# Expert weights of the mixture-of-experts stage: host layouts, transfers and matmul loops reorganised by contraction chunk

A Trainium2 kernel in Tile, reviewed for correctness before it was run.

## The reference

~~~python
import math
import jax, jax.numpy as jnp
from jax import lax
import numpy as np
D_MODEL = 1024
BATCH = 1
SEQ = 256
DEPTH = 2
HEAD_DIM = 64
ROPE_THETA = 10000.0
BLOCK_Q = 128
NEG_INF = -1e30
NORM_EPS = 1e-6
DA_HEADS = 4
DA_QK = DA_HEADS * 2 * HEAD_DIM
DA_V = DA_HEADS * 2 * HEAD_DIM
GRID_W = 64
NA_HEADS = 4
NA_WIDTH = NA_HEADS * HEAD_DIM
NA_WIN_ROWS = 8
NA_WIN_COLS = 16
DIL_CONFIGS = ((128, 1), (512, 4), (2048, 16))
DIL_GROUPS = 3
DIL_HEADS = 4
DIL_WIDTH = DIL_GROUPS * DIL_HEADS * HEAD_DIM
DIL_OUT = DIL_HEADS * HEAD_DIM
N_BRANCHES = 3
IN_SIZES = (DA_QK, DA_QK, DA_V, NA_WIDTH, NA_WIDTH, NA_WIDTH,
            DIL_WIDTH, DIL_WIDTH, DIL_WIDTH, N_BRANCHES * D_MODEL)
IN_WIDTH = 2 * DA_QK + DA_V + 3 * NA_WIDTH + 3 * DIL_WIDTH + N_BRANCHES * D_MODEL
N_GROUPS = 4
EXPERTS_PER_GROUP = 8
N_EXPERTS = N_GROUPS * EXPERTS_PER_GROUP
TOP_K_FINE = 2
EXPERT_HIDDEN = 512
MOE_BLOCK = 128
kernel_name = 'hybrid_diff_na_dilated_hmoe_adaln'
def rms_norm(x, g):
    xf = x.astype(jnp.float32)
    y = xf * lax.rsqrt(jnp.mean(xf * xf, axis=-1, keepdims=True) + NORM_EPS)
    return (y * g.astype(jnp.float32)).astype(x.dtype)
def rotary_tables(seq, dim, dtype):
    inv = 1.0 / (ROPE_THETA ** (jnp.arange(0, dim, 2, dtype=jnp.float32) / dim))
    ang = jnp.arange(seq, dtype=jnp.float32)[:, None] * inv[None, :]
    ang = jnp.concatenate([ang, ang], axis=-1)
    return jnp.cos(ang).astype(dtype), jnp.sin(ang).astype(dtype)
def apply_rotary(x, cos, sin):
    x1, x2 = jnp.split(x, 2, axis=-1)
    return x * cos + jnp.concatenate([-x2, x1], axis=-1) * sin
def diff_attention(q, k, v, lam_params, subln_g, lam_init, cos, sin):
    B, S, _ = q.shape
    H, dh = DA_HEADS, HEAD_DIM
    q = apply_rotary(q.reshape(B, S, H, 2, dh).transpose(0, 2, 3, 1, 4), cos, sin)
    k = apply_rotary(k.reshape(B, S, H, 2, dh).transpose(0, 2, 3, 1, 4), cos, sin)
    v = v.reshape(B, S, H, 2 * dh).transpose(0, 2, 1, 3)
    lp = lam_params.astype(jnp.float32)
    lam = jnp.exp(jnp.sum(lp[0] * lp[1])) - jnp.exp(jnp.sum(lp[2] * lp[3])) + lam_init
    nblk = S // BLOCK_Q
    qblocks = q.reshape(B, H, 2, nblk, BLOCK_Q, dh).transpose(3, 0, 1, 2, 4, 5)
    scale = HEAD_DIM ** -0.5
    def block(qi):
        s = jnp.einsum('bhmqd,bhmkd->bhmqk', qi, k).astype(jnp.float32) * scale
        p = jax.nn.softmax(s, axis=-1)
        a = p[:, :, 0] - lam * p[:, :, 1]
        return jnp.einsum('bhqk,bhkd->bhqd', a.astype(v.dtype), v)
    o = lax.map(block, qblocks)
    o = o.transpose(1, 0, 3, 2, 4).reshape(B, S, H, 2 * dh)
    o = rms_norm(o, subln_g) * (1.0 - lam_init)
    return o.reshape(B, S, H * 2 * dh)
def neighbourhood_attention(q, k, v, rpb):
    B, S, _ = q.shape
    H, dh = NA_HEADS, HEAD_DIM
    rows = S // GRID_W
    kh = min(NA_WIN_ROWS, rows)
    kw = NA_WIN_COLS
    L = kh * kw
    r = jnp.arange(rows)
    cq = jnp.arange(GRID_W)
    key_rows = jnp.clip(r - kh // 2, 0, rows - kh)[:, None] + jnp.arange(kh)[None, :]
    key_cols = jnp.clip(cq - kw // 2, 0, GRID_W - kw)[:, None] + jnp.arange(kw)[None, :]
    kidx = (key_rows[:, None, :, None] * GRID_W + key_cols[None, :, None, :]).reshape(rows, GRID_W, L)
    br = key_rows - r[:, None] + (NA_WIN_ROWS - 1)
    bc = key_cols - cq[:, None] + (NA_WIN_COLS - 1)
    bias = rpb[:, br[:, None, :, None], bc[None, :, None, :]]
    bias = bias.reshape(H, rows, GRID_W, L).transpose(1, 0, 2, 3).astype(jnp.float32)
    qr = q.reshape(B, rows, GRID_W, H, dh).transpose(1, 0, 3, 2, 4)
    kt = k.reshape(B, S, H, dh).transpose(0, 2, 1, 3)
    vt = v.reshape(B, S, H, dh).transpose(0, 2, 1, 3)
    scale = HEAD_DIM ** -0.5
    def row_block(args):
        qi, idx, bi = args
        kg = kt[:, :, idx]
        vg = vt[:, :, idx]
        s = jnp.einsum('bhqd,bhqld->bhql', qi, kg).astype(jnp.float32) * scale + bi
        p = jax.nn.softmax(s, axis=-1).astype(vg.dtype)
        return jnp.einsum('bhql,bhqld->bhqd', p, vg)
    o = lax.map(row_block, (qr, kidx, bias))
    return o.transpose(1, 0, 3, 2, 4).reshape(B, S, H * dh)
def dilated_group(q, k, v, window, dilation):
    B, H, S, dh = q.shape
    n_side = window // 2 // dilation
    offs = dilation * jnp.arange(-n_side, n_side + 1)
    nblk = S // BLOCK_Q
    qblocks = q.reshape(B, H, nblk, BLOCK_Q, dh).transpose(2, 0, 1, 3, 4)
    tblocks = jnp.arange(S).reshape(nblk, BLOCK_Q)
    scale = HEAD_DIM ** -0.5
    def block(args):
        qi, t = args
        pos = t[:, None] + offs[None, :]
        valid = (pos >= 0) & (pos < S)
        pos = jnp.clip(pos, 0, S - 1)
        kk = k[:, :, pos]
        vv = v[:, :, pos]
        s = jnp.einsum('bhqd,bhqld->bhql', qi, kk).astype(jnp.float32) * scale
        s = jnp.where(valid, s, NEG_INF)
        lse = jax.nn.logsumexp(s, axis=-1)
        p = jnp.exp(s - lse[..., None])
        return jnp.einsum('bhql,bhqld->bhqd', p.astype(vv.dtype), vv), lse
    o, lse = lax.map(block, (qblocks, tblocks))
    o = o.transpose(1, 2, 0, 3, 4).reshape(B, H, S, dh)
    lse = lse.transpose(1, 2, 0, 3).reshape(B, H, S)
    return o, lse
def dilated_attention(q, k, v, cos, sin):
    B, S, _ = q.shape
    G, H, dh = DIL_GROUPS, DIL_HEADS, HEAD_DIM
    q = apply_rotary(q.reshape(B, S, G, H, dh).transpose(2, 0, 3, 1, 4), cos, sin)
    k = apply_rotary(k.reshape(B, S, G, H, dh).transpose(2, 0, 3, 1, 4), cos, sin)
    v = v.reshape(B, S, G, H, dh).transpose(2, 0, 3, 1, 4)
    outs, lses = [], []
    for g, (window, dilation) in enumerate(DIL_CONFIGS):
        o, lse = dilated_group(q[g], k[g], v[g], window, dilation)
        outs.append(o)
        lses.append(lse)
    alpha = jax.nn.softmax(jnp.stack(lses, axis=0), axis=0)
    o = jnp.sum(alpha[..., None].astype(v.dtype) * jnp.stack(outs, axis=0), axis=0)
    return o.transpose(0, 2, 1, 3).reshape(B, S, H * dh)
def hybrid_mixer(h, w_in, da_lam, da_subln_g, lam_init, na_rpb, w_proj_a, w_proj_n, w_proj_d, w_out, cos, sin):
    z = h @ w_in
    splits = np.cumsum(IN_SIZES)[:-1].tolist()
    q_a, k_a, v_a, q_n, k_n, v_n, q_d, k_d, v_d, gates = jnp.split(z, splits, axis=-1)
    o_a = diff_attention(q_a, k_a, v_a, da_lam, da_subln_g, lam_init, cos, sin)
    o_n = neighbourhood_attention(q_n, k_n, v_n, na_rpb)
    o_d = dilated_attention(q_d, k_d, v_d, cos, sin)
    g_a, g_n, g_d = jnp.split(jax.nn.sigmoid(gates), N_BRANCHES, axis=-1)
    merged = g_a * (o_a @ w_proj_a) + g_n * (o_n @ w_proj_n) + g_d * (o_d @ w_proj_d)
    return merged @ w_out
def grouped_swiglu(xt, expert, weight, w1, w3, w2):
    N, D = xt.shape
    A = N * TOP_K_FINE
    flat_e = expert.reshape(-1)
    flat_w = weight.reshape(-1)
    order = jnp.argsort(flat_e)
    sorted_e = flat_e[order]
    tok = order // TOP_K_FINE
    sizes = jnp.bincount(flat_e, length=N_EXPERTS)
    padded = ((sizes + MOE_BLOCK - 1) // MOE_BLOCK) * MOE_BLOCK
    seg_start = jnp.cumsum(sizes) - sizes
    pad_end = jnp.cumsum(padded)
    pad_start = pad_end - padded
    dest = pad_start[sorted_e] + (jnp.arange(A) - seg_start[sorted_e])
    n_blocks = A // MOE_BLOCK + N_EXPERTS
    M = n_blocks * MOE_BLOCK
    slot_tok = jnp.zeros((M,), jnp.int32).at[dest].set(tok.astype(jnp.int32))
    slot_w = jnp.zeros((M,), jnp.float32).at[dest].set(flat_w[order])
    block_e = jnp.searchsorted(pad_end, jnp.arange(n_blocks) * MOE_BLOCK, side='right')
    block_e = jnp.minimum(block_e, N_EXPERTS - 1)
    xs = xt[slot_tok].reshape(n_blocks, MOE_BLOCK, D)
    def run(args):
        xb, e = args
        return (jax.nn.silu(xb @ w1[e]) * (xb @ w3[e])) @ w2[e]
    y = lax.map(run, (xs, block_e)).reshape(M, D)
    y = y * slot_w[:, None].astype(y.dtype)
    return jnp.zeros_like(xt).at[slot_tok].add(y)
def hier_moe(h, wg, bg, we, be, w1, w3, w2):
    B, S, D = h.shape
    xt = h.reshape(B * S, D)
    N = xt.shape[0]
    pg = jax.nn.softmax((xt @ wg + bg).astype(jnp.float32), axis=-1)
    pg_top, g_idx = lax.top_k(pg, 1)
    le = (xt @ we + be).astype(jnp.float32).reshape(N, N_GROUPS, EXPERTS_PER_GROUP)
    le = jnp.take_along_axis(le, g_idx[:, :, None], axis=1)[:, 0]
    pe_top, e_idx = lax.top_k(jax.nn.softmax(le, axis=-1), TOP_K_FINE)
    pe_top = pe_top / jnp.sum(pe_top, axis=-1, keepdims=True)
    weight = pg_top * pe_top
    expert = g_idx * EXPERTS_PER_GROUP + e_idx
    return grouped_swiglu(xt, expert, weight, w1, w3, w2).reshape(B, S, D)
def setup_inputs(seed: int = 0) -> dict:
    key = jax.random.key(seed)
    ks = jax.random.split(key, 24)
    f32 = jnp.float32
    D = D_MODEL
    def nrm(k, shape, scale):
        return jax.random.normal(k, shape, f32) * scale
    return {
        'x': nrm(ks[0], (BATCH, SEQ, D), 1.0),
        'c': nrm(ks[1], (BATCH, D), 1.0),
        'ada_w': nrm(ks[2], (DEPTH, D, 6 * D), 0.5 * D ** -0.5),
        'ada_b': nrm(ks[3], (DEPTH, 6 * D), 0.02),
        'mix_norm_g': 1.0 + nrm(ks[4], (DEPTH, D), 0.02),
        'ffn_norm_g': 1.0 + nrm(ks[5], (DEPTH, D), 0.02),
        'w_in': nrm(ks[6], (DEPTH, D, IN_WIDTH), D ** -0.5),
        'da_lambda': nrm(ks[7], (DEPTH, 4, HEAD_DIM), 0.1),
        'da_subln_g': 1.0 + nrm(ks[8], (DEPTH, 2 * HEAD_DIM), 0.02),
        'na_rpb': nrm(ks[9], (DEPTH, NA_HEADS, 2 * NA_WIN_ROWS - 1, 2 * NA_WIN_COLS - 1), 0.02),
        'w_proj_a': nrm(ks[10], (DEPTH, DA_V, D), DA_V ** -0.5),
        'w_proj_n': nrm(ks[11], (DEPTH, NA_WIDTH, D), NA_WIDTH ** -0.5),
        'w_proj_d': nrm(ks[12], (DEPTH, DIL_OUT, D), DIL_OUT ** -0.5),
        'w_out': nrm(ks[13], (DEPTH, D, D), D ** -0.5),
        'router_group_w': nrm(ks[14], (DEPTH, D, N_GROUPS), D ** -0.5),
        'router_group_b': nrm(ks[15], (DEPTH, N_GROUPS), 0.01),
        'router_expert_w': nrm(ks[16], (DEPTH, D, N_EXPERTS), D ** -0.5),
        'router_expert_b': nrm(ks[17], (DEPTH, N_EXPERTS), 0.01),
        'expert_w1': nrm(ks[18], (DEPTH, N_EXPERTS, D, EXPERT_HIDDEN), D ** -0.5),
        'expert_w3': nrm(ks[19], (DEPTH, N_EXPERTS, D, EXPERT_HIDDEN), D ** -0.5),
        'expert_w2': nrm(ks[20], (DEPTH, N_EXPERTS, EXPERT_HIDDEN, D), EXPERT_HIDDEN ** -0.5),
        'final_norm_g': 1.0 + nrm(ks[21], (D,), 0.02),
    }
def reference(x, c, ada_w, ada_b, mix_norm_g, ffn_norm_g, w_in, da_lambda, da_subln_g, na_rpb,
              w_proj_a, w_proj_n, w_proj_d, w_out, router_group_w, router_group_b,
              router_expert_w, router_expert_b, expert_w1, expert_w3, expert_w2, final_norm_g):
    B, S, D = x.shape
    cos, sin = rotary_tables(S, HEAD_DIM, x.dtype)
    c_act = jax.nn.silu(c)
    for l in range(DEPTH):
        mod = c_act @ ada_w[l] + ada_b[l]
        shift_m, scale_m, gate_m, shift_f, scale_f, gate_f = jnp.split(mod[:, None, :], 6, axis=-1)
        lam_init = 0.8 - 0.6 * math.exp(-0.3 * l)
        h = rms_norm(x, mix_norm_g[l]) * (1.0 + scale_m) + shift_m
        y = hybrid_mixer(h, w_in[l], da_lambda[l], da_subln_g[l], lam_init, na_rpb[l],
                         w_proj_a[l], w_proj_n[l], w_proj_d[l], w_out[l], cos, sin)
        x = x + gate_m * y
        h = rms_norm(x, ffn_norm_g[l]) * (1.0 + scale_f) + shift_f
        y = hier_moe(h, router_group_w[l], router_group_b[l], router_expert_w[l], router_expert_b[l],
                     expert_w1[l], expert_w3[l], expert_w2[l])
        x = x + gate_f * y
    return rms_norm(x, final_norm_g)
_drawn_inputs = setup_inputs
def setup_inputs(seed=0):
    import zlib
    import numpy as np
    out = dict(_drawn_inputs(seed))
    spreads = {}
    factors = {'mix_norm_g': 6.6,
     'ffn_norm_g': 3.247,
     'da_lambda': 2.686,
     'da_subln_g': 8.0,
     'na_rpb': 8.0,
     'router_group_b': 8.0,
     'router_expert_b': 5.169,
     'final_norm_g': 2.749}
    for name, (base, spread) in spreads.items():
        noise = np.random.default_rng([zlib.crc32(name.encode()), seed]).standard_normal(out[name].shape)
        drawn = base * np.exp(spread * noise) if base else spread * noise
        out[name] = __import__('jax').numpy.asarray(drawn.astype(out[name].dtype))
    for name, factor in factors.items():
        out[name] = (out[name] * factor).astype(out[name].dtype)
    return out
~~~

## The kernel before

This version passed the check below.

Parts that the change does not touch are left out, as marked.

~~~python
import math
from contextlib import ExitStack
import numpy as np
import concourse.bass as bass
import concourse.tile as tile
from concourse import mybir
from concourse.bass import ds
F32 = mybir.dt.float32
F32R = mybir.dt.float32r
BF16 = mybir.dt.bfloat16
I32 = mybir.dt.int32
U32 = mybir.dt.uint32
AF = mybir.ActivationFunctionType
OP = mybir.AluOpType
AX = mybir.AxisListType
PSUM = bass.MemoryType.PSUM
SP = mybir.EngineType.SP
P = 128
SEQ = 256
D = 1024
KD = D // P
DEPTH = 2
NE = 32
NG = 4
EPG = NE // NG
HID = 512
CAP = 32
PAIRS = 10
GE = P // CAP
NGRP = NE // GE
EPS = 1e-6
NEG = -1e30
NL = 8 + NE
C_ID, C_IOTA, C_END = 0, P, P + 40
SEGS = [
# ... lines 36 to 49 left out
class Kernel:
    def __init__(self, ctx, tc, io):
        self.ctx, self.tc, self.nc, self.io = ctx, tc, tc.nc, io
        ep = ctx.enter_context
        self.cst = ep(tc.tile_pool(name="cst", bufs=1))
        self.wk = ep(tc.tile_pool(name="wk", bufs=1))
        self.slots = ep(tc.tile_pool(name="slots", bufs=PAIRS))
        self.halves = {}
        self.pending = []
        self.dram = ep(tc.tile_pool(name="dram", bufs=1, space=bass.MemoryType.DRAM))
        self.ps = ep(tc.tile_pool(name="ps", bufs=1, space=PSUM))
    def pair(self):
        return self.slots.tile([P, 4096], F32, name="rg")
    def slot(self, of=""):
        half = self.halves.pop(of, None)
        if half is None:
# ... lines 66 to 68 left out
    def acc(self):
        return self.ps.tile([P, 512], F32, name="acc", tag="acc", bufs=4)
    def misc(self):
        return self.ps.tile([P, 512], F32, name="misc", tag="misc", bufs=3)
    def adap(self):
        return self.ps.tile([P, 512], F32, name="adap", tag="adap", bufs=1)
    def mm(self, out, lhsT, rhs, start, stop, **kw):
        return self.nc.tensor.matmul(out, lhsT, rhs, start=start, stop=stop, **kw)
    def setup(self):
        nc, io, cst = self.nc, self.io, self.cst
        self.grb = cst.tile([P, D], F32, name="grb")
        cc = self.grb[:, 512:512 + KD]
        nc.sync.dma_start(cc, io["c"])
        self.k1 = cst.tile([P, C_END], F32, name="k1")
        self.x = cst.tile([P, 2, D], F32, name="x")
        self.mcol = [cst.tile([P, 4, KD], F32, name=f"mcol{l}") for l in range(DEPTH)]
        self.gcol = [cst.tile([P, 2, KD], F32, name=f"gcol{l}") for l in range(DEPTH)]
        self.acol = [cst.tile([P, 4, KD], F32, name=f"acol{l}") for l in range(DEPTH)]
        self.rwg, self.cb = cst.tile([P, KD, NL], F32, name="rwg"), cst.tile([P, NL], F32, name="cb")
        self.ident, self.iota = self.k1[:, C_ID:C_ID + P], self.k1[:, C_IOTA:]
        self.tri = cst.tile([P, P], BF16, name="tri")
        one, one16 = cst.tile([P, 1], F32, name="one"), cst.tile([P, 1], BF16, name="one16")
# ... lines 91 to 93 left out
        sc = self.sc = cst.tile([P, KD], F32, name="sc")
# ... lines 95 to 97 left out
        self.grow = self.dram.tile([2 * DEPTH, D], F32, name="grow")
# ... lines 99 to 108 left out
    def small_loads(self, pr, lp):
        nc, io, cst = self.nc, self.io, self.cst
        self.neglam = []
        for l in range(DEPTH):
# ... lines 113 to 115 left out
            sm = cst.tile([P, 2], F32, name="lps")
            nc.vector.reduce_sum(sm, pr, axis=AX.X)
            ex = cst.tile([P, 2], F32, name="lpe")
            nc.scalar.activation(ex, sm, AF.Exp)
            nl = cst.tile([P, 1], F32, name=f"nl{l}")
# ... lines 121 to 126 left out
    SEC = {0: ("col", 0), 1: ("col", 1), 2: ("row", 0), 3: ("col", 2), 4: ("col", 3), 5: ("row", 1)}
    def ada_part(self, l, s, h):
# ... lines 129 to 137 left out
        else:
            V = nc.vector
# ... lines 140 to 170 left out
    FILL = (0, 1, 0, 3, 0, 2, 2, 3, 2, 2, 3, 2, 3, 0, 1), (0, 0, 2, 2, 2, 2, 2, 2, 1, 3, 0, 0, 0, 0, 0)
    MOVED = (2, 3, 4, 5)
# ... lines 173 to 191 left out
    def rsqrt(self, v):
        V = self.nc.vector
        w = self.cst.tile([P, 4, 2], F32, name="rsq", bufs=2)
# ... lines 195 to 207 left out
    def new_sums(self, n=2):
        self.ssq = self.cst.tile([P, 2, n + 1], F32, name=f"ssq{n}", bufs=2)
# ... lines 210 to 212 left out
    def rstd(self):
        v = self.cst.tile([P, 2], F32, name="rstd", bufs=2)
# ... lines 215 to 229 left out
    def hilo(self):
        return (self.wk.tile([P, KD, 256], F32R, name=nm, tag=tag) for nm, tag in (("hi", "w8a"), ("lo", "w8b")))
    def modulated(self, l):
# ... lines 233 to 237 left out
        R = self.acc()[:, :256]
# ... lines 239 to 252 left out
        return hi, lo
    def to_hilo(self, src, done):
        nc = self.nc
        hi, lo = self.hilo()
# ... lines 257 to 269 left out
    def split(self, w, early=False):
        nc, n = self.nc, w.shape[1]
        whi, wlo = (self.wk.tile([P, n, 1024 // n], F32R, name=f"{nm}{n}", tag=tag, bufs=2)
# ... lines 273 to 298 left out
    HOLD = 4
    AHEAD = 1
    CHAIN = 4
    PARTS = (0, 1), (1, 1), (2, 2), (4, 2), (6, 2)
# ... lines 303 to 309 left out
    @staticmethod
    def wide(banks, cs=slice(0, 512)):
        return [(banks[t], False, t, cs, True) for t in range(2)]
    def mixer(self, l, fill):
# ... lines 314 to 327 left out
        M = self.xT.rearrange("p k n -> p (k n)")
# ... lines 329 to 370 left out
        def chunk(n):
# ... lines 372 to 380 left out
            for kind, c0, wd, dst in SEGS[n]:
# ... lines 382 to 396 left out
                else:
                    evac.append(lambda z=z, kind=kind, dst=dst: place(z, kind, (qT2 if kind[1] == "q" else kT2)[dst]))
            pieces = [(k, w[k // 4][:, k % 4:k % 4 + 2]) for k in range(0, KD, 2)]
            if n == 0:
# ... lines 401 to 403 left out
        def place(z, kind, d):
            if kind[0] == "n":
                nc.scalar.mul(d, z, 0.125 if kind == "nq" else 1.0)
                return
            cos, sin = (bc(self.rope[:, i, :], 1, 2) for i in range(2))
# ... lines 409 to 428 left out
        srcs = [(0, 4), (4, 2), (6, 2)]
        for half in range(2):
            w = [self.slot().rearrange("p (k n) -> p k n", k=4) for _ in range(2)]
            for b in range(2):
                nc.sync.dma_start(w[b], io["w_proj"][l, half, b].rearrange("p (k n) -> p k n", k=4))
            for bi, (k0, nk) in enumerate(srcs):
                o = [self.acc(), self.acc()]
                self.gemm([(k, w[k // 4][:, k % 4:k % 4 + 2]) for k in range(k0, k0 + nk, 2)], hi, lo,
                          self.flipped(o[0], 0) + self.flipped(o[1], 256))
                for i in range(2):
                    g, m = ga[4 * bi + 2 * half + i], tok[half][:, 512 * i:512 * (i + 1)]
                    nc.vector.scalar_tensor_tensor(g if bi else m, g, 1.0, o[i], op0=OP.add, op1=OP.mult)
                    if bi:
                        (nc.vector if half else nc.gpsimd).tensor_add(m, m, g)
        hi, lo = self.to_hilo(None, [tok[i // 2][:, 512 * (i % 2):512 * (i % 2 + 1)].rearrange(
            "p (a n) -> p a n", a=2) for i in range(4)])
# ... lines 445 to 449 left out
        def turned(c, ts):
# ... lines 451 to 453 left out
            for t in ts:
                for kk in range(2):
                    nc.tensor.transpose(p[:, kk, t, :], self.x[:, t, 2 * c + kk::KD], self.ident)
            ts = slice(ts[0], ts[-1] + 1)
            nc.scalar.copy(xT[c][:, :, ts, :], p[:, :, ts, :])
        def router(c, ts):
            for t in ts:
                for kk in range(2):
                    k = 2 * c + kk
                    self.mm(self.lg[:, 64 * t:64 * t + NL], xT[c][:, kk, t, :], self.rwg[:, k, :],
                            k == 0 and t == 0, k == KD - 1, skip_group_check=True)
        def update(c, t, z):
# ... lines 466 to 470 left out
        for c in range(4):
            w = self.slot().rearrange("p (k n) -> p k n", k=KD)
            nc.sync.dma_start(w, io["w_out"][l, c].rearrange("p (k n) -> p k n", k=KD))
            z = [self.acc()[:, :256] for _ in range(2)]
            prods = self.wide(z, slice(0, 256))
            pieces = [(k, w[:, k:k + 4]) for k in (0, 4)]
            if c < 3:
# ... lines 478 to 490 left out
            for t in range(2):
                turned(c, (t,))
                router(c, (t,))
    def pt(self, src, n, name="PT"):
        nc = self.nc
        p = self.misc()
        for i in range(n):
            nc.tensor.transpose(p[:, i * P:(i + 1) * P], src(i), self.ident)
        s = self.work(name)
        nc.scalar.copy(s[:, :n * P], p[:, :n * P])
        return s.rearrange("p (a n) -> p a n", a=4)
    def scores(self, parts):
        both = [self.misc(), self.misc()]
        for q, k, tq, ks, o in parts:
            for i, ps in enumerate(both):
                r = slice(64 * i, 64 * i + 64)
                self.mm(ps[:, o:o + ks.stop - ks.start], q[r, tq * P:(tq + 1) * P], k[r, ks], True, True)
        return both
    def diff_attention(self, l, qT, kT, va, oh):
        nc = self.nc
        sm = self.cst
        for h in range(4):
            A = self.work("A").rearrange("p (t n) -> p t n", t=2)
            ss = sm.tile([P, 2], F32, name="da_ss", bufs=2)
            nm = sm.tile([P, 2, 2], F32, name="da_nm", tag="da_nm", bufs=2)
            s = sm.tile([P, 2, 2], F32, name="da_s", tag="da_s", bufs=4)
            E = []
            both = self.scores([(qT[h // 2][:, h % 2], kT[h // 2][:, h % 2], tq, slice(0, 256), tq * 256)
                                for tq in range(2)])
            for m, ps in enumerate(both):
                nc.vector.reduce_max(nm[:, m, :], ps.rearrange("p (t n) -> p t n", t=2), axis=AX.X, negate=True)
                nc.vector.tensor_scalar(nm[:, m, :], nm[:, m, :], 0.125, None, op0=OP.mult)
                E.append(self.work("E").rearrange("p (t n) -> p t n", t=2))
                for tq in range(2):
                    nc.scalar.activation(E[m][:, tq, :], ps[:, tq * 256:(tq + 1) * 256], AF.Exp, scale=0.125,
                                         bias=nm[:, m, tq:tq + 1], accum_out=s[:, m, tq:tq + 1])
            ri = sm.tile([P, 2, 2], F32, name="da_r", bufs=2)
            nc.vector.reciprocal(ri, s)
            cf = sm.tile([P, 2], F32, name="da_c", bufs=2)
# ... lines 530 to 536 left out
            for tq in range(2):
                for kt in range(2):
                    self.mm(po[:, tq * P:(tq + 1) * P], pt[:, 2 * tq + kt, :],
                            va[:, kt, h * P:(h + 1) * P], kt == 0, kt == 1)
            for tq in range(2):
# ... lines 542 to 550 left out
    def na_attention(self, l, qT, kT, vn, bias, oT):
        nc = self.nc
        sm = self.cst
        for hp in range(2):
            pts = []
            both = self.scores([(qT[2][:, hp], kT[2][:, hp], tq, slice(0, 256), tq * 256) for tq in range(2)])
            for h, ps in zip((2 * hp, 2 * hp + 1), both):
                E = self.work("E").rearrange("p (t n) -> p t n", t=2)
                nm = sm.tile([P, 2], F32, name="na_nm", tag="da_nm", bufs=2)
                s = sm.tile([P, 2], F32, name="na_s", tag="da_s", bufs=4)
# ... lines 561 to 567 left out
                for tq in range(2):
                    nc.vector.tensor_scalar(E[:, tq, :], E[:, tq, :], s[:, tq:tq + 1], None, op0=OP.mult)
                pts.append(self.pt(lambda i: E[:, i % 2, (i // 2) * P:(i // 2 + 1) * P], 4, "PD"))
            po = self.misc()
            for kt in range(2):
                for hh in range(2):
                    h = 2 * hp + hh
                    self.mm(po[64 * hh:64 * hh + 64, :256], vn[:, kt, h * 64:(h + 1) * 64],
                            pts[hh][:, 2 * kt:2 * kt + 2, :], kt == 0, kt == 1)
            nc.scalar.copy(oT[:, hp, :], po[:, :256])
    def dil_attention(self, l, qT, kT, vd, oT):
        nc = self.nc
        sm = self.cst
        for hp in range(2):
            po = None
            for tq in range(2):
                pts = []
                mine = slice(tq * P, (tq + 1) * P)
                both = self.scores([(qT[3 + g][:, hp], kT[3 + g][:, hp], tq, mine if g else slice(0, 256),
                                     128 * g + 128 if g else 0) for g in range(3)])
                for ps in both:
                    s = sm.tile([P, 2], F32, name="dl_s", tag="da_s", bufs=4)
                    E = self.work("E")
# ... lines 591 to 594 left out
                    nc.vector.tensor_scalar(E, E, s[:, 1:2], None, op0=OP.mult)
                    pts.append(self.pt(lambda i: E[:, i * P:(i + 1) * P], 4, "PD"))
                po = self.misc()
                for i in range(4):
                    for hh in range(2):
                        c = (max(0, i - 1) * 4 + 2 * hp + hh) * 64
                        self.mm(po[64 * hh:64 * hh + 64, :P], vd[:, i if i < 2 else tq, c:c + 64], pts[hh][:, i, :],
                                i == 0, i == 3)
                nc.scalar.copy(oT[:, hp, tq * P:(tq + 1) * P], po[:, :P])
    def moe(self, l):
        nc, tc, io = self.nc, self.tc, self.io
        wk = self.wk
        xn = wk.tile([P, 2, D], F32, name="xn", tag="w8a")
        sw = wk.tile([P, 1024], F32, name="sw", tag="w4a", bufs=2)
        self.WS, self.sw, self.used = sw[:, :256].rearrange("p (t n) -> p t n", t=2), sw, 256
        b0 = wk.tile([P, 1024], F32, name="b0", tag="w4b", bufs=2)
        b1 = wk.tile([P, 1024], F32, name="b1", tag="w4b", bufs=2)
        self.S2 = [b0[:, 256 * i:256 * i + 256].rearrange("p (t n) -> p t n", t=2) for i in range(2)]
        self.ST2 = [b0[:, 512 + 256 * i:768 + 256 * i] for i in range(2)]
        self.a1, self.aT1 = b1[:, :512], b1[:, 512:].rearrange("p (k n) -> p k n", k=4)
        self.turn = 0
        gf, sf = self.mcol[l][:, 3, :], self.mcol[l][:, 2, :]
        r = self.rstd()
        rs = [r[:, t:t + 1] for t in range(2)]
        posm, wt, cnt, weights = self.route(l, rs)
        for t in range(2):
            nc.scalar.mul(xn[:, t, :], self.x[:, t, :], rs[t])
        self.gate_row(l, 1)
        xg = wk.tile([P, 2, KD, P], F32, name="xg", tag="w8b")
        self.xn_f, self.xg2 = xn, xg
        w1v, w3v = (io[n][l].rearrange("e (p j) h -> p e j h", p=P) for n in ("w1", "w3"))
        w2v = io["w2"][l].rearrange("e (p k) d -> p e k d", p=P)
        for g in range(NGRP):
            if g == 2:
                self.overflow(l, posm, wt, cnt, gf, sf)
            if g == NGRP - 1:
                self.new_sums(4)
            es = slice(g * GE, (g + 1) * GE)
            S = self.S2[g % 2]
            nc.vector.tensor_tensor(S.rearrange("p t (e s) -> p t e s", s=CAP),
                                    bc(bc(self.iota[:, 1:CAP + 1], 1, GE), 1, 2), bc(posm[:, :, es], 3, CAP),
                                    op=OP.is_equal)
            xg = self.gather(S, gf, sf, g == 0)
            if g == 0:
                weights()
            WS = self.WS
            for t in range(2):
                nc.vector.tensor_tensor(WS[:, t, :].rearrange("p (e s) -> p e s", s=CAP),
                                        S[:, t, :].rearrange("p (e s) -> p e s", s=CAP),
                                        bc(wt[:, t, es], 2, CAP), op=OP.mult)
            if g < NGRP - 1:
                ST = self.slots_t(WS, self.ST2[self.turn])
            h1, h3 = self.acc(), self.acc()
            if g == 0:
                self.first_products(h1, h3, io["w13"][l], xg)
            for hh, v in ((h1, w1v), (h3, w3v)) if g else ():
                w = self.matrices(v, es, KD)
                for k in range(KD):
                    self.strips(hh, xg, [m[:, k, :] for m in w], k)
            if g == 0:
                self.longest(cnt)
            aT = self.act_t(h1, h3)
            y = [self.acc(), self.acc()]
            if g == NGRP - 1:
                self.last_group(l, y, aT, self.slots_t(WS, self.a1[:, :256]), io["w2c"][l])
                continue
            w = self.matrices(w2v, es, 4)
            for k in range(4):
                for half in range(2):
                    for e in range(GE):
                        self.mm(y[half][32 * e:32 * e + 32, :], aT[:, k, 32 * e:32 * e + 32],
                                w[e][:, k, half * 512:(half + 1) * 512], start=(k == 0), stop=(k == 3))
            self.combine(y, ST)
    def matrices(self, v, es, rows):
        w = []
        for e in range(es.start, es.stop):
            w.append(self.pair().rearrange("p (r n) -> p r n", r=rows))
            self.nc.sync.dma_start(w[-1], v[:, e])
        return w
    def strips(self, hh, xg, w, k):
        for e in range(GE):
            self.mm(hh[32 * e:32 * e + 32, :], xg[:, k, 32 * e:32 * e + 32], w[e], start=(k == 0), stop=(k == KD - 1))
    def first_products(self, h1, h3, w13, xg):
        for k0 in range(0, KD, 2):
            for i, hh in enumerate((h1, h3)):
                w = []
                for k in (k0, k0 + 1):
                    w.append(self.slot().rearrange("p (e h) -> p e h", e=GE))
                    self.nc.sync.dma_start(w[-1], w13[i, k].rearrange("p (e h) -> p e h", e=GE))
                for k in (k0, k0 + 1):
                    self.strips(hh, xg, [w[k - k0][:, e, :] for e in range(GE)], k)
                    if hh is h1:
                        self.more()
    def last_group(self, l, y, aT, ST, w2c):
        nc = self.nc
        Y = self.wk.tile([P, D], F32, name="Y", tag="w4a", bufs=2)
        if l == DEPTH - 1:
            self.fg = self.slot("long")[:, :D]
            nc.sync.dma_start(self.fg, bass.AP(tensor=self.io["fg"].tensor, offset=0, ap=[[0, P], [1, D]]))
            self.o = self.wk.tile([P, 2, D], F32, name="o", tag="w8a")
        else:
            self.xT = self.slot("long").rearrange("p (k n) -> p k n", k=KD)
        for c in range(4):
            cs, o = slice(256 * c, 256 * (c + 1)), 256 * (c % 2)
            w = []
            for b in range(2):
                src = w2c[c, b].rearrange("p (e k d) -> p e k d", e=2, k=4)
                w.append(self.slot().rearrange("p (e k d) -> p e k d", e=2, k=4))
                n = 1 if c == 3 else 2
                for e in range(0, 2, n):
                    nc.sync.dma_start(w[b][:, e:e + n], src[:, e:e + n])
            for e in range(GE):
                for k in range(4):
                    self.mm(y[c // 2][32 * e:32 * e + 32, o:o + 256], aT[:, k, 32 * e:32 * e + 32],
                            w[e // 2][:, e % 2, k, :], start=(k == 0), stop=(k == 3))
            nc.vector.tensor_mul(Y[:, cs], y[c // 2][:, o:o + 256], self.grb[:, cs])
            for t in range(2):
                p = self.misc()
                self.mm(p[:, :256], ST[:, t * P:(t + 1) * P], Y[:, cs], True, True)
                nc.vector.tensor_add(self.x[:, t, cs], self.x[:, t, cs], p[:, :256])
                self.square(t, c, self.x[:, t, cs], p[:, :256])
                if l == DEPTH - 1:
                    nc.gpsimd.tensor_mul(self.o[:, t, cs], self.x[:, t, cs], self.fg[:, cs])
            if l < DEPTH - 1:
                self.raw_t(c)
    def gather(self, S, gf, sf, first=False):
        nc = self.nc
        self.turn = 1 - self.turn
        xg = self.xg2[:, self.turn]
        def some(k0, n, late):
            p = self.misc()
            for kk in range(n):
                for t in range(2):
                    i = self.mm(p[:, kk * P:(kk + 1) * P], self.xn_f[:, t, k0 + kk::KD], S[:, t, :], t == 0, t == 1)
                    if late:
                        self.tc.keep_in_program_order(i)
            for kk in range(n):
                k = k0 + kk
                nc.vector.tensor_scalar(xg[:, k, :], p[:, kk * P:(kk + 1) * P], gf[:, k:k + 1], sf[:, k:k + 1],
                                        op0=OP.mult, op1=OP.add)
        todo = [(k, n, k >= self.AHEAD) for k, n in self.PARTS] if first else [(k, 4, False) for k in (0, 4)]
        while todo and not todo[0][2]:
            some(*todo.pop(0))
        self.more = lambda: todo and some(*todo.pop(0))
        return xg
    def slots_t(self, WS, ST):
        nc = self.nc
# ... lines 742 to 745 left out
        return ST
    def act_t(self, h1, h3):
        nc, a, aT = self.nc, self.a1, self.aT1
        nc.scalar.activation(a, h1, AF.Silu)
        nc.vector.tensor_mul(a, a, h3)
        p = self.misc()
        for k in range(4):
# ... lines 753 to 755 left out
    def combine(self, y, ST):
        nc = self.nc
        Y = self.wk.tile([P, D], F32, name="Y", tag="w4a", bufs=2)
        for half in range(2):
            hs = slice(half * 512, (half + 1) * 512)
            nc.vector.tensor_mul(Y[:, hs], y[half], self.grb[:, hs])
        for t in range(2):
            for half in range(2):
                hs = slice(half * 512, (half + 1) * 512)
                p = self.misc()
                self.mm(p, ST[:, t * P:(t + 1) * P], Y[:, hs], True, True)
                nc.vector.tensor_add(self.x[:, t, hs], self.x[:, t, hs], p)
    def small(self, sh, nm, dt=F32):
# ... lines 769 to 772 left out
        if len(sh) > 1:
            a = a.rearrange("p (a b) -> p a b", a=sh[0]) if len(sh) == 2 else \
                a.rearrange("p (a b c) -> p a b c", a=sh[0], b=sh[1])
        return a if dt is F32 else a.bitcast(dt)
    def route(self, l, rs):
        nc = self.nc
        V, sm = nc.vector, self.small
        posm, wt, cnt = sm([2, NE], "posm"), sm([2, NE], "wt"), sm([NE], "cnt")
        self.mark = self.used
        lg = sm([2, NL], "lg")
# ... lines 783 to 789 left out
        V.tensor_tensor(og, bc(self.iota[:, :NG], 1, 2), ig[:, :, 0:1].to_broadcast([P, 2, NG]), op=OP.not_equal)
        le = sm([2, NE], "le")
        me, ie = sm([2, 8], "me"), sm([2, 8], "ie", U32)
        for t in range(2):
# ... lines 794 to 796 left out
            V.max_index(ie[:, t], me[:, t], le[:, t])
        o2 = [sm([2, NE], f"o{i}") for i in range(2)]
        for i in range(2):
            V.tensor_tensor(o2[i], bc(self.iota[:, :NE], 1, 2), ie[:, :, i:i + 1].to_broadcast([P, 2, NE]),
                            op=OP.is_equal)
        Ab = sm([NE], "Ab", BF16).rearrange("p (t e) -> p t e", t=2)
        V.tensor_add(Ab, o2[0], o2[1])
        p = self.misc()
        pp = p[:, :64].rearrange("p (t e) -> p t e", t=2)
        self.mm(pp[:, 0], self.tri, Ab[:, 0], True, True)
        self.mm(pp[:, 1], self.ones, Ab[:, 0], True, False)
        self.mm(pp[:, 1], self.tri, Ab[:, 1], False, True)
        V.scalar_tensor_tensor(posm, pp, 1.0, Ab, op0=OP.add, op1=OP.mult)
        return posm, wt, cnt, lambda: self.weights(wt, cnt, Ab, lg, mg, me, o2)
    def weights(self, wt, cnt, Ab, lg, mg, me, o2):
# ... lines 812 to 818 left out
        nc.scalar.activation(ex, ex, AF.Exp)
        gs, w2 = sm([2], "gs"), sm([2, 2], "w2")
        V.reduce_sum(gs, dg, axis=AX.X)
        V.scalar_tensor_tensor(gs, ex, 1.0, gs, op0=OP.add, op1=OP.mult)
        V.reciprocal(w2[:, :, 0], gs)
        V.tensor_mul(w2[:, :, 1], w2[:, :, 0], ex)
        for i in range(2):
            V.tensor_mul(o2[i], o2[i], w2[:, :, i:i + 1].to_broadcast([P, 2, NE]))
        V.tensor_add(wt, o2[0], o2[1])
        pc = self.misc()
        for t in range(2):
            self.mm(pc[:, :NE], self.ones, Ab[:, t], t == 0, t == 1)
        V.tensor_copy(cnt, pc[:, :NE])
    def longest(self, cnt):
        V = self.nc.vector
        top, self.topi = self.small([1], "top"), self.small([1], "topi", I32)
        self.tc.keep_in_program_order(V.reduce_max(top, cnt, axis=AX.X))
        V.tensor_copy(self.topi, top)
    def overflow(self, l, posm, wt, cnt, gf, sf):
        nc, tc, io, sm = self.nc, self.tc, self.io, self.small
        V = nc.vector
        why = "a count of tokens, bounded by the shapes"
        most = nc.values_load(self.topi[0:1, 0:1], min_val=0, max_val=SEQ, skip_runtime_bounds_check_because=why)
        with tc.If(most > CAP):
            self.used = self.mark
            nb, scan = sm([NE], "nb"), [sm([2 * NE], f"scan{i}") for i in range(2)]
            V.tensor_scalar(nb, cnt, float(CAP), None, op0=OP.is_gt)
            V.scalar_tensor_tensor(nb, cnt, float(CAP + P), nb, op0=OP.is_gt, op1=OP.add)
            for sc in scan:
                V.memset(sc, 0.0)
            V.tensor_copy(scan[0][:, NE:], nb)
            for i in range(5):
                a, b, d = scan[i % 2], scan[(i + 1) % 2], 1 << i
                V.tensor_add(b[:, NE:], a[:, NE:], a[:, NE - d:2 * NE - d])
            end = scan[1][:, NE:]
            beg = sm([NE], "beg")
            V.tensor_sub(beg, end, nb)
            toti = sm([1], "toti", I32)
            V.tensor_copy(toti, end[:, NE - 1:NE])
            bt = sm([1], "bt")
            V.memset(bt, 0.0)
# ... lines 860 to 863 left out
    def overflow_block(self, l, posm, wt, beg, end, bt, gf, sf, sm, why):
        nc, io = self.nc, self.io
        V = nc.vector
        sel, tmp = sm([NE], "sel"), sm([2, NE], "tmp")
        V.tensor_scalar(sel, beg, bt, None, op0=OP.is_le)
        V.scalar_tensor_tensor(sel, end, bt, sel, op0=OP.is_gt, op1=OP.mult)
        V.tensor_mul(tmp[:, 0], sel, self.iota[:, :NE])
        V.tensor_mul(tmp[:, 1], sel, beg)
        eb = sm([2], "eb")
        V.reduce_sum(eb, tmp, axis=AX.X)
        ei = sm([1], "ei", I32)
        V.tensor_copy(ei, eb[:, 0:1])
        e = nc.values_load(ei[0:1, 0:1], engines=(SP,), min_val=0, max_val=NE - 1,
                           skip_runtime_bounds_check_because=why)
        low = sm([1], "low")
# ... lines 879 to 881 left out
        V.tensor_mul(tmp, posm, bc(sel, 1, 2))
        V.reduce_sum(pb, tmp, axis=AX.X)
        V.tensor_scalar(pb, pb, low, -1.0, op0=OP.subtract, op1=OP.add)
        V.tensor_mul(tmp, wt, bc(sel, 1, 2))
        V.reduce_sum(wb, tmp, axis=AX.X)
        S, WS, iota = self.S2[1], self.WS, sm([P], "iota")
        nc.sync.dma_start(iota, io["iota"])
        for t in range(2):
            V.tensor_scalar(S[:, t, :], iota, pb[:, t:t + 1], None, op0=OP.is_equal)
            V.tensor_scalar(WS[:, t, :], S[:, t, :], wb[:, t:t + 1], None, op0=OP.mult)
        xg = self.gather(S, gf, sf)
        ST = self.slots_t(WS, self.ST2[self.turn])
        h1, h3 = self.acc(), self.acc()
        for b in range(2):
            for hh, nm in ((h1, "w1"), (h3, "w3")):
                w = self.slot("over").rearrange("p (e j h) -> p e j h", e=1, j=4)
                src = io[nm][l][ds(e, 1)].rearrange("e (p j) h -> p e j h", p=P)
                nc.sync.dma_start(w, src[:, :, 4 * b:4 * b + 4, :])
                for jj in range(4):
                    k = 4 * b + jj
                    self.mm(hh, xg[:, k, :], w[:, 0, jj, :], k == 0, k == KD - 1)
        aT = self.act_t(h1, h3)
        y = [self.acc(), self.acc()]
        for b in range(2):
            w = self.slot("over").rearrange("p (e k d) -> p e k d", e=1, k=2)
            src = io["w2"][l][ds(e, 1)].rearrange("e (p k) d -> p e k d", p=P)
            nc.sync.dma_start(w, src[:, :, 2 * b:2 * b + 2, :])
            for kk in range(2):
                k = 2 * b + kk
                for half in range(2):
                    self.mm(y[half], aT[:, k, :], w[:, 0, kk, half * 512:(half + 1) * 512], k == 0, k == 3)
        self.combine(y, ST)
        V.tensor_scalar(bt, bt, 1.0, None, op0=OP.add)
    def final(self):
# ... lines 916 to 918 left out
        for t in range(2):
            o = self.o[:, t, :]
            if t:
                nc.scalar.mul(o, o, r[:, 1:2])
            else:
                nc.vector.tensor_scalar(o, o, r[:, 0:1], None, op0=OP.mult)
            nc.sync.dma_start(ov[:, t, :], o)
    def run(self):
        self.setup()
        ada = lambda l, s: [lambda h=h: self.ada_part(l, s, h) for h in range(4)]
        for i, f in enumerate(ada(0, 0) + ada(0, 1)):
            if i == 2:
                self.first_loads()
            f()
        fill = [[f for l, s in parts for f in ada(l, s)] for parts in (
            [(0, s) for s in (2, 3, 4, 5)] + [(1, s) for s in range(6) if s not in self.MOVED],
            [(1, s) for s in self.MOVED])]
        for l in range(DEPTH):
            self.mixer(l, fill[l])
            self.moe(l)
        self.final()
def layout(inputs):
    g = {k: np.asarray(v) for k, v in inputs.items()}
    a = {}
    a["x"] = g["x"].reshape(SEQ, D)
    a["c"] = g["c"].reshape(P, KD)
    a["ada_w"] = g["ada_w"].reshape(DEPTH, P, 4, 2, 6, D).transpose(0, 4, 2, 1, 3, 5).reshape(DEPTH, 6, 4, P, 2 * D)
    a["w_in"] = g["w_in"].reshape(DEPTH, 2, 4, P, 15, 512).transpose(0, 4, 1, 3, 2, 5).reshape(DEPTH, 15, 2, P, 2048)
    km = lambda v: np.swapaxes(v.reshape(v.shape[:-1] + (KD, P)), -1, -2)
    pm = lambda v: v.reshape(v.shape[:-1] + (P, KD))
    ab = g["ada_b"].reshape(DEPTH, 6, D)
    a["adab_col"] = np.stack([km(ab[:, 0]), km(ab[:, 1]), pm(ab[:, 3]), pm(ab[:, 4])], axis=2)
    rows = ab[:, [2, 5]].reshape(DEPTH, 2, 4, 256)
    a["adab_row"] = np.repeat(rows, 32, axis=2)
    a["g_col"] = np.stack([km(g["mix_norm_g"]), pm(g["ffn_norm_g"])], axis=2)
    a["lam"], a["subg"] = g["da_lambda"], g["da_subln_g"]
    tok = np.stack([2 * np.arange(P), 2 * np.arange(P) + 1], axis=0)
    kt = tok.reshape(-1)
    q, k = tok.T[:, :, None], kt[None, None, :]
    ql, qc, kl, kc = q // 64, q % 64, k // 64, k % 64
    c0 = np.clip(qc - 8, 0, 48)
    inside = (kc >= c0) & (kc < c0 + 16)
    br = np.broadcast_to(kl - ql + 7, inside.shape)
    bcol = np.where(inside, kc - qc + 15, 0)
    rp = g["na_rpb"][:, :, br, bcol]
    nab = np.where(inside[None, None], rp, np.float32(NEG)).astype(rp.dtype)
    a["nab"] = nab.transpose(0, 2, 3, 1, 4)
    wp = np.concatenate([g[n] for n in ("w_proj_a", "w_proj_n", "w_proj_d")], axis=1)
    a["w_proj"] = wp.reshape(DEPTH, 2, 4, P, 2, 512).transpose(0, 4, 1, 3, 2, 5).reshape(DEPTH, 2, 2, P, 2048)
    wo = np.swapaxes(g["w_out"].reshape(DEPTH, D, P, KD), -1, -2).reshape(DEPTH, KD, P, 4, 256)
    a["w_out"] = wo.transpose(0, 3, 2, 1, 4).reshape(DEPTH, 4, P, 2048)
    pad = np.zeros((DEPTH, D, 8 - NG), g["router_group_w"].dtype)
    rw = np.concatenate([g["router_group_w"], pad, g["router_expert_w"]], axis=-1)
    a["rw"] = rw.reshape(DEPTH, P, KD, NL)
    pad = np.full((DEPTH, 8 - NG), NEG, g["router_group_b"].dtype)
    a["rb"] = np.concatenate([g["router_group_b"], pad, g["router_expert_b"]], axis=-1)
    a["w1"], a["w3"], a["w2"] = g["expert_w1"], g["expert_w3"], g["expert_w2"]
    a["fg"] = g["final_norm_g"]
    w13 = np.stack([a["w1"][:, :GE], a["w3"][:, :GE]], axis=1).reshape(DEPTH, 2, GE, P, KD, HID)
    a["w13"] = w13.transpose(0, 1, 4, 3, 2, 5).reshape(DEPTH, 2, KD, P, GE * HID)
    w2c = a["w2"][:, NE - GE:].reshape(DEPTH, 2, GE // 2, P, 4, 4, 256)
    a["w2c"] = w2c.transpose(0, 5, 1, 3, 2, 4, 6).reshape(DEPTH, 4, 2, P, 2048)
    f = np.float32
    k1 = np.zeros((P, C_END), f)
    pi = np.arange(P)
    k1[:, C_ID:C_ID + P] = np.eye(P, dtype=f)
    k1[:, C_IOTA:] = np.arange(C_END - C_IOTA)
    a["tri"] = (pi[:, None] < pi[None, :]).astype(f)
    a["iota"] = np.tile(pi.astype(f), (P, 1))
    a["k1"] = k1
    inv = f(1.0) / (f(10000.0) ** (np.arange(0, 64, 2, dtype=f) / f(64)))
    ang = np.arange(SEQ, dtype=f)[:, None] * inv[None, :].astype(f)
    ang = np.concatenate([ang, ang], axis=-1).astype(f)
    cos, sin = np.cos(ang).astype(f), np.sin(ang).astype(f)
    sin[:, :32] *= -1
    tab = np.stack([cos, sin], axis=0)[:, kt]
    a["rope"] = np.tile(tab.transpose(2, 0, 1), (2, 1, 1))
    dm = np.zeros((P, 2, 512), f)
    dm[:, :, :256] = np.where(np.abs(q - k) <= 64, 0, NEG)
    same = lambda n: np.where((pi[:, None] % n) == (pi[None, :] % n), 0, NEG)
    dm[:, :, 256:384] = same(2)[:, None, :]
    dm[:, :, 384:] = same(8)[:, None, :]
    a["dmask"] = dm
    return {n: np.ascontiguousarray(v) for n, v in a.items()}
def build(tc, **io):
    with ExitStack() as ctx:
        Kernel(ctx, tc, io).run()
def kernel(**inputs):
    import concourse.bacc as bacc
    from concourse.bass_utils import run_bass_kernel_spmd
    arrays = layout(inputs)
    nc = bacc.Bacc("TRN2", target_bir_lowering=False, num_devices=1)
    io = {n: nc.dram_tensor(n, v.shape, mybir.dt.from_np(v.dtype), kind="ExternalInput").ap()
          for n, v in arrays.items()}
    io["out"] = nc.dram_tensor("out", (SEQ, D), F32, kind="ExternalOutput").ap()
    with tile.TileContext(nc, schedule_with_timeline_sim=True) as tc:
        build(tc, **io)
    r = run_bass_kernel_spmd(nc, [arrays], core_ids=[0])
    return r.results[0]["out"].reshape(1, SEQ, D)
~~~

## The change

The change streams the expert weights one contraction chunk at a time instead of one expert matrix at a time. The host packs w1 and w3 of a group's four experts into one 16 KiB row per partition and chunk (`w13`), and packs w2 the same way (`w2g`, with `w2c` regrouped for the last group). Each transfer then fills one `pair()` and can be used as soon as it lands, so matmuls need not wait for four whole matrices. Group 0 no longer needs its own path, and three helper methods go away.

~~~diff
--- before.py
+++ after.py
@@ -621,10 +621,8 @@
             nc.scalar.mul(xn[:, t, :], self.x[:, t, :], rs[t])
         self.gate_row(l, 1)
         xg = wk.tile([P, 2, KD, P], F32, name="xg", tag="w8b")
         self.xn_f, self.xg2 = xn, xg
-        w1v, w3v = (io[n][l].rearrange("e (p j) h -> p e j h", p=P) for n in ("w1", "w3"))
-        w2v = io["w2"][l].rearrange("e (p k) d -> p e k d", p=P)
         for g in range(NGRP):
             if g == 2:
                 self.overflow(l, posm, wt, cnt, gf, sf)
             if g == NGRP - 1:
@@ -644,48 +642,34 @@
                                         bc(wt[:, t, es], 2, CAP), op=OP.mult)
             if g < NGRP - 1:
                 ST = self.slots_t(WS, self.ST2[self.turn])
             h1, h3 = self.acc(), self.acc()
-            if g == 0:
-                self.first_products(h1, h3, io["w13"][l], xg)
-            for hh, v in ((h1, w1v), (h3, w3v)) if g else ():
-                w = self.matrices(v, es, KD)
-                for k in range(KD):
-                    self.strips(hh, xg, [m[:, k, :] for m in w], k)
+            for k in range(KD):
+                w = self.pair()
+                nc.sync.dma_start(w, io["w13"][l, g, k])
+                w = w.rearrange("p (i e h) -> p i e h", i=2, e=GE)
+                for i, hh in enumerate((h1, h3)):
+                    for e in range(GE):
+                        cs = slice(32 * e, 32 * e + 32)
+                        self.mm(hh[cs, :], xg[:, k, cs], w[:, i, e, :], start=(k == 0), stop=(k == KD - 1))
+                if g == 0:
+                    self.more()
             if g == 0:
                 self.longest(cnt)
             aT = self.act_t(h1, h3)
             y = [self.acc(), self.acc()]
             if g == NGRP - 1:
                 self.last_group(l, y, aT, self.slots_t(WS, self.a1[:, :256]), io["w2c"][l])
                 continue
-            w = self.matrices(w2v, es, 4)
             for k in range(4):
+                w = self.pair()
+                nc.sync.dma_start(w, io["w2g"][l, g, k])
+                w = w.rearrange("p (e d) -> p e d", e=GE)
                 for half in range(2):
                     for e in range(GE):
                         self.mm(y[half][32 * e:32 * e + 32, :], aT[:, k, 32 * e:32 * e + 32],
-                                w[e][:, k, half * 512:(half + 1) * 512], start=(k == 0), stop=(k == 3))
+                                w[:, e, half * 512:(half + 1) * 512], start=(k == 0), stop=(k == 3))
             self.combine(y, ST)
-    def matrices(self, v, es, rows):
-        w = []
-        for e in range(es.start, es.stop):
-            w.append(self.pair().rearrange("p (r n) -> p r n", r=rows))
-            self.nc.sync.dma_start(w[-1], v[:, e])
-        return w
-    def strips(self, hh, xg, w, k):
-        for e in range(GE):
-            self.mm(hh[32 * e:32 * e + 32, :], xg[:, k, 32 * e:32 * e + 32], w[e], start=(k == 0), stop=(k == KD - 1))
-    def first_products(self, h1, h3, w13, xg):
-        for k0 in range(0, KD, 2):
-            for i, hh in enumerate((h1, h3)):
-                w = []
-                for k in (k0, k0 + 1):
-                    w.append(self.slot().rearrange("p (e h) -> p e h", e=GE))
-                    self.nc.sync.dma_start(w[-1], w13[i, k].rearrange("p (e h) -> p e h", e=GE))
-                for k in (k0, k0 + 1):
-                    self.strips(hh, xg, [w[k - k0][:, e, :] for e in range(GE)], k)
-                    if hh is h1:
-                        self.more()
     def last_group(self, l, y, aT, ST, w2c):
         nc = self.nc
         Y = self.wk.tile([P, D], F32, name="Y", tag="w4a", bufs=2)
         if l == DEPTH - 1:
@@ -697,17 +681,17 @@
         for c in range(4):
             cs, o = slice(256 * c, 256 * (c + 1)), 256 * (c % 2)
             w = []
             for b in range(2):
-                src = w2c[c, b].rearrange("p (e k d) -> p e k d", e=2, k=4)
-                w.append(self.slot().rearrange("p (e k d) -> p e k d", e=2, k=4))
+                src = w2c[c, b].rearrange("p (k e d) -> p k e d", k=2, e=GE)
+                w.append(self.slot().rearrange("p (k e d) -> p k e d", k=2, e=GE))
                 n = 1 if c == 3 else 2
-                for e in range(0, 2, n):
-                    nc.sync.dma_start(w[b][:, e:e + n], src[:, e:e + n])
-            for e in range(GE):
-                for k in range(4):
+                for k in range(0, 2, n):
+                    nc.sync.dma_start(w[b][:, k:k + n], src[:, k:k + n])
+            for k in range(4):
+                for e in range(GE):
                     self.mm(y[c // 2][32 * e:32 * e + 32, o:o + 256], aT[:, k, 32 * e:32 * e + 32],
-                            w[e // 2][:, e % 2, k, :], start=(k == 0), stop=(k == 3))
+                            w[k // 2][:, k % 2, e, :], start=(k == 0), stop=(k == 3))
             nc.vector.tensor_mul(Y[:, cs], y[c // 2][:, o:o + 256], self.grb[:, cs])
             for t in range(2):
                 p = self.misc()
                 self.mm(p[:, :256], ST[:, t * P:(t + 1) * P], Y[:, cs], True, True)
@@ -973,12 +957,14 @@
     pad = np.full((DEPTH, 8 - NG), NEG, g["router_group_b"].dtype)
     a["rb"] = np.concatenate([g["router_group_b"], pad, g["router_expert_b"]], axis=-1)
     a["w1"], a["w3"], a["w2"] = g["expert_w1"], g["expert_w3"], g["expert_w2"]
     a["fg"] = g["final_norm_g"]
-    w13 = np.stack([a["w1"][:, :GE], a["w3"][:, :GE]], axis=1).reshape(DEPTH, 2, GE, P, KD, HID)
-    a["w13"] = w13.transpose(0, 1, 4, 3, 2, 5).reshape(DEPTH, 2, KD, P, GE * HID)
-    w2c = a["w2"][:, NE - GE:].reshape(DEPTH, 2, GE // 2, P, 4, 4, 256)
-    a["w2c"] = w2c.transpose(0, 5, 1, 3, 2, 4, 6).reshape(DEPTH, 4, 2, P, 2048)
+    w13 = np.stack([a["w1"], a["w3"]], axis=1).reshape(DEPTH, 2, NGRP, GE, P, KD, HID)
+    a["w13"] = w13.transpose(0, 2, 5, 4, 1, 3, 6).reshape(DEPTH, NGRP, KD, P, 2 * GE * HID)
+    w2 = a["w2"].reshape(DEPTH, NGRP, GE, P, 4, D)
+    a["w2g"] = w2[:, :NGRP - 1].transpose(0, 1, 4, 3, 2, 5).reshape(DEPTH, NGRP - 1, 4, P, GE * D)
+    w2c = w2[:, NGRP - 1].reshape(DEPTH, GE, P, 2, 2, 4, 256)
+    a["w2c"] = w2c.transpose(0, 5, 3, 2, 4, 1, 6).reshape(DEPTH, 4, 2, P, 2048)
     f = np.float32
     k1 = np.zeros((P, C_END), f)
     pi = np.arange(P)
     k1[:, C_ID:C_ID + P] = np.eye(P, dtype=f)
~~~

## The check

The check is the build for the chip, then a run in the instruction-level simulator with its race detector on. The run must end, and the outputs must be finite and agree with the reference within bounds. The ways it can end:

A. it passes
B. a data race: two accesses to the same memory (SBUF, PSUM or DRAM) that nothing orders, a PSUM bank conflict among them
C. a semaphore race: a wait that different increments can meet, or an increment or clear that is not ordered with a wait and can change what the wait sees
D. deadlock or hang: instructions wait on each other for ever, whether the build finds the cycle, the simulator stops, or the run times out
E. NaN or inf turns up in an output or on the way
F. wrong values: finite, but they differ from the reference by more than the check allows
G. a read of memory that was never written or still holds another tile's data, or an access out of bounds
H. the build refuses the kernel: no space, an operand or instruction that the hardware rules do not allow, or a check of the builder such as low-precision accumulation
I. the chip stops the program with an error

## The review, before the run

**Layouts (highest risk).**
- `w13` is reshaped to (DEPTH, i, NGRP, GE, P, KD, HID), and `transpose(0, 2, 5, 4, 1, 3, 6)` gives (DEPTH, g, k, p, i, e, h). The row holds 2·4·512 = 4096 floats, exactly one `pair()`. The kernel reads it back with `"p (i e h) -> p i e h", i=2, e=GE`. D splits as p·8+k, as in the old `"e (p j) h"` view and in `self.xn_f[:, t, k0 + kk::KD]`. Index i=0 is w1 and feeds `h1`; i=1 is w3 and feeds `h3`.
- `w2g` becomes (DEPTH, g, k, p, e, d), with 4·1024 = 4096 floats. The hidden index is p·4+k, as before. It has only NGRP−1 groups, and the loop does `continue` at the last group before it would read `io["w2g"][l, 7, k]`.
- `w2c` has axes (DEPTH, e, p, kb, kk, c, d), transposed to (DEPTH, c, kb, p, kk, e, d), 2·4·256 = 2048. The kernel uses `w[k // 2][:, k % 2, e, :]`, which is k = 2·kb+kk. This is right.
- `overflow_block` still reads `io["w1"]`, `io["w3"]` and `io["w2"]`, which stay in `layout`.

**PSUM.** The Trainium skill's PSUM page says a starting matmul clears written-bits over the whole bank in the quadrants it writes.
- `hh[cs, :]` puts each expert in its own quadrant, so four groups open at once do not disturb each other. `h1` and `h3` are separate `acc` banks. The old `strips` already ran k outside e.
- `last_group` is the doubtful place, because it moves from e outside to k outside. For odd c, the k=0 start clears bits over columns 0–255 too. That sum already ended at k=3 of the even c, and its data is not cleared. The later k of the odd c find their own bits set by k=0. The bank is read by `nc.vector.tensor_mul(Y[:, cs], ...)` before the next c, and Tile orders accesses to the same bank.
- `acc` has four buffers: `h1`, `h3` and two `y`. This is unchanged.

**Group 0 pipeline.**
- `some(0,1)` runs in `gather`. Then `self.more()` after k=0 makes chunk 1, after k=1 chunks 2–3, after k=2 chunks 4–5, and after k=3 chunks 6–7. Every `xg[:, k, :]` is traced before its reader.
- Calls after k=4..7 find an empty `todo` and do nothing.
- The matmuls under `keep_in_program_order` wait only for earlier PE work, which needs earlier pairs. `misc` tiles are taken in the same order as before, and each is evacuated by work that depends on nothing later.

**Slots.**
- There are ten pairs. The old groups 1–7 needed four pairs live for one product, while the new loop needs one at a time. A group still uses 8+4 pairs, and the last group 8 pairs plus its slots.
- Group 0 used 16 half slots, an even number. Replacing them with 8 whole pairs leaves the parity of `self.halves` unchanged for `last_group`. A leftover half, if one existed, would only hold one of ten pairs.
- The overflow branch takes six "over" halves, or three whole pairs. It comes before group 2's pairs in tag order, so a prefetch cannot starve it.
- A pair is reused only after its matmuls, and Tile generates that wait. There are no manual semaphores in the change.

**Transfers and operands.** Each source row is a contiguous 16 KiB run over 128 partitions, and both sides are [P, 4096]. The c=3 split in `last_group` slices the same k range on both sides, [P, 1, 4, 256]. Moving operands stay [128, 512] or [128, 256] in float32, within one bank. `w13` is 256 MiB in DRAM, far below HBM capacity.

**Numerics.** Every output element still sums k in ascending order with the same operands, so results should match the earlier version. Routing is untouched.

**Leftovers.** No call to `matrices`, `strips` or `first_products` remains in the visible code, and `w1v`, `w3v` and `w2v` have no remaining use.

Least trusted: the reordered accumulation in `last_group`, together with the regrouped `w2c`. Both close when worked through.

A 0.92, B 0.01, C 0.01, D 0.02, E 0.005, F 0.015, G 0.005, H 0.01, I 0.005.
Forecast: A.

## The result

The version passed the check. It also gave the right result on a Trainium2 chip.

## Which parts matter

Each of these was run through the same check:

- the change without its part at lines 666 to 687 (from `w[e][:, k, half * 512:(half + 1) * 512], start=(k == 0), stop=(k == 3)`) of the kernel before: was refused by the build ("IndexError: too many indices for AP: access pattern is 2-dimensional, but 3 were indexed /   line 1021, in kernel: build(tc, **io) /   line 1011, in build: Kernel(ctx, tc, io).run()")
- the change without its part at lines 701 to 709 (from `src = w2c[c, b].rearrange("p (e k d) -> p e k d", e=2, k=4)`) of the kernel before: gave wrong values ("output 0 (1, 256, 1024): relative error 5.742e-01 (under 2e-2 is asked for); farthest at (0, 35, 148): -12.612908363342285 for 12.680927276611328")

## Why

The change moves one index order through three places that must agree: the host transpose, the view laid over the tile, and the indices in the matmul loop. All three moved together. The runs with a part left out show what happens when one lags.

**`w2c` and its reader.** The host now writes each row in the order kk, e, d. The kernel lays `"p (k e d) -> p k e d", k=2, e=GE` over it and reads `w[k // 2][:, k % 2, e, :]`, with k = 2·kb+kk. Both the old and new orders fill 2·4·256 = 8·256 = 2048 floats, so a mismatch raises no error.

The run without this part shows it: the old reader over the new rows gave a relative error of 5.742e-01. The old reader asks half e//2 for block 4·(e%2)+k. In the new row that block is chunk 2·(e//2)+e%2 = e of expert k. Expert and chunk are swapped, and only the four cases with e = k come out right. The tile sizes, transfers and matmul shapes stay legal.

**`w13` and `w2g`.** One `w13` row holds i, e, h = 2·4·512 = 4096 floats, and one `w2g` row holds e, d = 4·1024 = 4096, each exactly one `pair()`. The row is read with `"p (i e h) -> p i e h", i=2, e=GE` and with `"p (e d) -> p e d", e=GE`. The splits p·8+k for D and p·4+k for the hidden index are those of the removed views. Swapping i and e in one `w13` view or transpose alone would keep the size and mix w1 with w3 (not run).

The other left-out part kept `w[e][:, k, half * 512:(half + 1) * 512]`. There `w` is now one tile, `w[e]` has two dimensions, and the build refused three indices. That run shows that this mismatch of rank is caught at the build; it says nothing about the numbers.

**Accumulation in PSUM.** `last_group` now runs k outside e, so four sums are open at once in one bank. The page "PSUM — Partial Sum Buffer" says a starting matmul clears the written-bits of the whole bank, but only in the 32-partition quadrants it writes. The outputs `y[c // 2][32 * e:32 * e + 32, o:o + 256]` put each expert in its own quadrant. For c = 1 and 3 the first chunk clears bits over the other half of the columns too, but that half was finished in the trip before and clearing leaves the data. Opening both column halves of one bank together, each with its own start, would have lost partial sums (not run).

**Group 0.** Chunk 0 of `xg` is made in `gather`. The calls to `self.more()` make chunk 1 after k=0, 2–3 after k=1, 4–5 after k=2 and 6–7 after k=3. Each reader comes later in the code, and the four calls after that find an empty list. Calling `more()` less often could trace a matmul ahead of its writer (not run).

**Slots.** Groups 0–6 take 8 pairs, then 4, as the old groups 1–6 did; the last group takes 8 pairs and then half slots, as before. The matmuls of one chunk read one pair, where an old product of groups 1–7 needed four. Tile orders reuse of a pair, and the build and the simulated run ended.

The evidence does not settle whether the `tc.If(most > CAP)` branch ran on the inputs used. It was left on `io["w1"]`, `io["w3"]` and `io["w2"]`, which the host still supplies. Nothing shown gives times before or after.

## On a chip

The version also gave the right result on a Trainium2 chip, so the layouts and the sums held there for that run. Whether the overflow branch ran there is not shown, and neither is the speed.

## The review in hindsight

The forecast of A was right. The deciding step was working the host transposes out axis by axis against the kernel's views, above all "The kernel uses `w[k // 2][:, k % 2, e, :]`, which is k = 2·kb+kk". The left-out run on that part shows that this was where a silent error could sit.

The second step that counted was taking the new loop order in `last_group` quadrant by quadrant and then column half by column half, instead of treating the interleaving as harmless.

One small claim went further than its support: that the matmuls under `keep_in_program_order` "wait only for earlier PE work". What that call guarantees is not shown in the code, so the absence of a cycle was inferred there. The build and the run bore it out.

## What to carry to other kernels

When packed weights are reordered, write out the flat index on the host side and on the kernel side and compare them. If both orders have the same size, a half-made change can be accepted and give wrong numbers, as it did here for `w2c`; the build refused the other left-out part because it used more indices than the view has dimensions. When the contraction loop moves outside, check that sums open together in one PSUM bank, each with its own start, sit in different 32-partition quadrants, or that each column half is finished before the next one starts.
